# A change to a kernel

A Trainium2 kernel in raw Bass for eight cores. Each change is traced through the code before it is run; then its result is given, and at the end why.

## The inputs

From the reference program:

~~~python
D_MODEL = 2048
BATCH = 4
SEQ = 2048
DEPTH = 2
DEC_BATCH = 32
DEC_SEQ = 1
PAST_LEN = 16384
PAGE_SIZE = 128
N_HEADS = 16
KV_HEADS = 4
HEAD_DIM = 64
GROUP = N_HEADS // KV_HEADS
ATTN_W = N_HEADS * HEAD_DIM
KV_W = KV_HEADS * HEAD_DIM
WINDOW = 128
ATTN_SCALE = HEAD_DIM ** -0.5
NEG_INF = -1e30
N_BUCKETS = 32
MAX_DISTANCE = 128
CONV_W = D_MODEL // 4
CONV_K = 3
POOL_W = D_MODEL // 4
POOL_WINDOWS = (2, 4, 8, 16)
N_POOL_GROUPS = 4
POOL_GROUP = POOL_W // N_POOL_GROUPS
POOL_PREV = 15
IN_W = ATTN_W + 2 * KV_W + 3 * CONV_W + POOL_W
D_FF = 5632
DEEPNORM_ALPHA = (2 * DEPTH) ** 0.25
DEEPNORM_BETA = (8 * DEPTH) ** -0.25
LN_EPS = 1e-5
kernel_name = "hymba_swa_conv_pool_deepnorm_step"
def setup_inputs(seed: int = 0) -> dict:
    key = jax.random.key(seed)
    ks = jax.random.split(key, 24)
    nrm = lambda kk, shape, s=1.0: jax.random.normal(kk, shape, jnp.float32) * s
    wc = min(WINDOW, PAST_LEN)
    return {
        'x_prompt': nrm(ks[0], (BATCH, SEQ, D_MODEL)),
        'x_sample': nrm(ks[1], (DEC_BATCH, DEC_SEQ, D_MODEL)),
        'cache_k': nrm(ks[2], (DEPTH, DEC_BATCH, wc, KV_HEADS, HEAD_DIM)),
        'cache_v': nrm(ks[3], (DEPTH, DEC_BATCH, wc, KV_HEADS, HEAD_DIM)),
        'state_conv': nrm(ks[4], (DEPTH, DEC_BATCH, CONV_K - 1, CONV_W)),
        'state_pool': nrm(ks[5], (DEPTH, DEC_BATCH, POOL_PREV, POOL_W)),
        'state_ffn': nrm(ks[6], (DEPTH, DEC_BATCH, CONV_K - 1, 2 * D_FF)),
        'rel_table': nrm(ks[7], (N_BUCKETS, N_HEADS), 0.5),
        'w_in': nrm(ks[8], (DEPTH, D_MODEL, IN_W), D_MODEL ** -0.5),
        'conv_w': nrm(ks[9], (DEPTH, CONV_K, CONV_W), CONV_K ** -0.5),
        'pool_w': nrm(ks[10], (DEPTH, N_POOL_GROUPS, POOL_GROUP, POOL_GROUP), POOL_GROUP ** -0.5),
        'pool_scale': 1.0 + nrm(ks[11], (DEPTH, POOL_W), 0.1),
        'sinks': nrm(ks[12], (DEPTH, N_HEADS), 0.5),
        'w_o': nrm(ks[13], (DEPTH, D_MODEL, D_MODEL), D_MODEL ** -0.5 * DEEPNORM_BETA),
        'ln1_g': 1.0 + nrm(ks[14], (DEPTH, D_MODEL), 0.02),
        'ln1_b': nrm(ks[15], (DEPTH, D_MODEL), 0.02),
        'w_up': nrm(ks[16], (DEPTH, D_MODEL, 2 * D_FF), D_MODEL ** -0.5),
        'ffn_conv_w': nrm(ks[17], (DEPTH, CONV_K, 2 * D_FF), CONV_K ** -0.5),
        'w_down': nrm(ks[18], (DEPTH, D_FF, D_MODEL), D_FF ** -0.5 * DEEPNORM_BETA),
        'ln2_g': 1.0 + nrm(ks[19], (DEPTH, D_MODEL), 0.02),
        'ln2_b': nrm(ks[20], (DEPTH, D_MODEL), 0.02),
    }
~~~

## The kernel

This version passes the check below. Parts that the changes do not touch are left out, as marked.

~~~python
import collections
import contextlib
import math
import numpy as np
import concourse.bass as bass
import concourse.mybir as mybir
from concourse.bass_utils import run_bass_kernel_spmd
F32 = mybir.dt.float32
BF16 = mybir.dt.bfloat16
ALU = mybir.AluOpType
AF = mybir.ActivationFunctionType
AX = mybir.AxisListType
D = 2048
NCH = 16
SEQ = 2048
SHIFT = 34
NMS = (1024 + SHIFT, 1024 - SHIFT)
NS = 4
INW = 3584
DFF = 5632
NPAIR = DFF // 128
NFT = 2 * NPAIR
WIN = 128
ALPHA = 4.0 ** 0.25
SCALE = 64 ** -0.5
EPS = 1e-5
NEG = -1e30
ATTNW = 1024
JBS = [12, 12, 12, 8]
SLOTS = [list(range(0, 12)), [12, 13, 14, 15, 0, 1, 2, 3, 4, 5, 6, 7],
         [8, 9, 10, 11, 0, 1, 2, 3, 4, 5, 6, 7], [12, 13, 14, 15, 8, 9, 10, 11]]
Geo = collections.namedtuple("Geo", "H NM NP NT BASE XB GRP XLD KG")
def geometry(half):
    nm = NMS[half]
    h = 260 if half else 256
    nt = h + nm + NS
    if half:
        g0 = [(128, 512), (512, 896), (896, nt)]
        g1 = [(256, 512)] + g0[1:]
        return Geo(h, nm, h + nm, nt, 128, 0, [g0, g1], g0 + [(0, 128)], [[(0, 512)] + g0[1:], [(128, 512)] + g0[1:]])
    g = [(256, 640), (640, 1024), (1024, nt)]
    return Geo(h, nm, h + nm, nt, 256, 248, [g, g], g, [g, g])
GEO = (geometry(0), geometry(1))
XW = max(g.NT - g.BASE for g in GEO)
XTW = max(g.NT - g.XB for g in GEO)
XGW = [384, 384, max(g.NT - g.GRP[0][2][0] for g in GEO), 128]
NSLOT = 4
NFIRST = 4
class _Ins:
    __slots__ = ("eng", "fn", "deps", "dma", "sig", "val", "semi", "pos", "fsz")
    def __init__(self, eng, fn, dma):
        self.eng = eng
        self.fn = fn
        self.deps = set()
        self.dma = dma
        self.sig = False
        self.val = 0
        self.semi = -1
        self.pos = 0
        self.fsz = 0
class _Rec:
    def __getattr__(self, name):
        return lambda *a, **k: (name, a, k)
_REC = _Rec()
class Prog:
    ENGS = ("pe", "act", "dve", "pool", "sp")
    NDMA = 8
    def __init__(self, nc):
        self.nc = nc
        self.ins = []
        self.lastw = {}
        self.readers = {}
        self.dma_n = {e: 0 for e in self.ENGS}
        self.dma_hist = {e: [] for e in self.ENGS}
        self.npos = {e: 0 for e in self.ENGS}
    def add(self, eng, fn, reads=(), writes=(), dma=False):
        idx = len(self.ins)
        ins = _Ins(eng, fn(_REC), dma)
        psr = [r for r in reads if isinstance(r, tuple) and r[0] == "ps"]
        if psr:
            writes = list(writes) + psr
        for r in reads:
            w = self.lastw.get(r)
            if w is not None:
                ins.deps.add(w)
        for r in writes:
            w = self.lastw.get(r)
            if w is not None:
                ins.deps.add(w)
            rl = self.readers.get(r)
            if rl:
                ins.deps.update(rl)
        for r in reads:
            self.readers.setdefault(r, []).append(idx)
        for r in writes:
            self.lastw[r] = idx
            self.readers[r] = []
        if dma:
            n = self.dma_n[eng]
            self.dma_n[eng] = n + 1
            ins.semi = n % self.NDMA
            ins.val = 16 * (n // self.NDMA + 1)
            hist = self.dma_hist[eng]
            if n >= self.NDMA:
                ins.deps.add(hist[n - self.NDMA])
            hist.append(idx)
        ins.deps.discard(idx)
        ins.pos = self.npos[eng]
        self.npos[eng] += 1
        try:
            o_ = ins.fn[2].get("out")
            ins.fsz = o_.free_size() if o_ is not None else ins.fn[1][0].free_size()
        except Exception:
            ins.fsz = 0
        self.ins.append(ins)
        return idx
    def pe(self, fn, reads=(), writes=()):
        return self.add("pe", fn, reads, writes)
    def act(self, fn, reads=(), writes=()):
        return self.add("act", fn, reads, writes)
    def dve(self, fn, reads=(), writes=()):
        return self.add("dve", fn, reads, writes)
    def dma(self, eng, fn, reads=(), writes=()):
        return self.add(eng, fn, reads, writes, dma=True)
# ... lines 125 to 149 left out
    def self_hazard(self, ins, p):
        return ins.eng in ("dve", "act", "pool") and not p.dma and p.eng == ins.eng
    def run(self, engname, engobj, esem, dsem):
        waited = {}
# ... lines 154 to 179 left out
def emit(nc, flag, progs):
    ENGS = Prog.ENGS
    for p in progs:
        p.settle()
    with contextlib.ExitStack() as st:
        esem = {e: st.enter_context(nc.semaphore(f"es_{e}")) for e in ENGS}
        dsem = {e: [st.enter_context(nc.semaphore(f"ds_{e}{i}")) for i in range(Prog.NDMA)]
                for e in ENGS if any(p.dma_n[e] > 0 for p in progs)}
        block = st.enter_context(nc.Block())
        def both(name, eng):
            v = eng.value_load(flag, min_val=0, max_val=1)
            with eng.If(v == 0):
                progs[0].run(name, eng, esem, dsem)
            with eng.Else():
                progs[1].run(name, eng, esem, dsem)
        block.tensor(lambda e: both("pe", e))
        block.scalar(lambda e: both("act", e))
        block.vector(lambda e: both("dve", e))
        block.gpsimd(lambda e: both("pool", e))
        block.sync(lambda e: both("sp", e))
def fence(P, old, new):
    deps = []
    for o in old:
        w = P.lastw.get(o)
        if w is not None:
            deps.append(w)
        deps.extend(P.readers.get(o, ()))
    for n in new:
        P.readers.setdefault(n, []).extend(deps)
class Slabs:
    def __init__(self, P, tiles):
        self.P, self.tiles = P, tiles
        self.plan = []
        self.loaded = 0
        self.used = 0
        self.released = 0
    def load_next(self):
        i = self.loaded
        if i >= len(self.plan):
            return
        self.loaded += 1
        key, parts, nc_ = self.plan[i]
        t = self.tiles[i % NSLOT]
        for h, (ap, nk) in enumerate(parts):
            self.P.dma("pool", lambda e, t=t, ap=ap, h=h, nk=nk: e.dma_start(out=t[:, h * 2048:h * 2048 + nk * nc_], in_=ap),
                       writes=[("slab", i % NSLOT, h)])
    def get(self, key):
        i = self.used
        assert self.plan[i][0] == key, (self.plan[i][0], key)
        assert i < self.loaded
        self.used += 1
        _, parts, nc_ = self.plan[i]
        t = self.tiles[i % NSLOT]
        half = parts[0][1]
        def lhs(k, m):
            o = (k // half) * 2048 + (k % half) * nc_ + m * 128
            return t[:, o:o + 128], ("slab", i % NSLOT, k // half)
        def full(k):
            o = (k // half) * 2048 + (k % half) * nc_
            return t[:, o:o + nc_], ("slab", i % NSLOT, k // half)
        lhs.full = full
        return lhs
    def release(self):
        self.released += 1
        if self.loaded < self.released + NSLOT:
            self.load_next()
def build():
    nc = bass.Bass("TRN2", target_bir_lowering=False)
    def din(name, shape, dt=F32):
        return nc.dram_tensor(name, list(shape), dt, kind="ExternalInput").ap()
    def dout(name, shape):
        return nc.dram_tensor(name, list(shape), F32, kind="ExternalOutput").ap()
# ... lines 252 to 277 left out
    flag = nc.dram_tensor("flag", [1, 1], mybir.dt.int32, kind="ExternalInput").ap()
# ... lines 279 to 287 left out
    spill = nc.dram_tensor("spill", [128, NCH, XW], F32, kind="Internal").ap()
    st = contextlib.ExitStack()
    with st:
        def sb(name, shape, dt=F32):
            return st.enter_context(nc.sbuf_tensor(name, list(shape), dt))
# ... lines 293 to 296 left out
        SCW = 420
        NSCR = 6
# ... lines 299 to 320 left out
        rden = sb("rden", [128, 512])
        rstd_t = [sb(f"rstd{i}", [128, 384]) for i in range(2)]
        PSB = [st.enter_context(nc.psum_tensor(f"ps{i}", [128, 512], F32)) for i in range(8)]
        def program(half):
            geo = GEO[half]
            H, NP, NT, BASE, XB, GRP, XLD = geo.H, geo.NP, geo.NT, geo.BASE, geo.XB, geo.GRP, geo.XLD
            LB = (NT - 1) // 128
            P = Prog(nc)
            SM = Slabs(P, slab_t)
# ... lines 330 to 332 left out
            def overlay(names, shape, dt=F32):
# ... lines 334 to 345 left out
                v = v[:, 0:per]
                if len(shape) == 1:
                    return v
                letters = "abcdef"[:len(shape)]
                kw = {ch: s for ch, s in zip(letters, shape)}
                return v.rearrange("p (" + " ".join(letters) + ") -> p " + " ".join(letters), **kw)
# ... lines 352 to 365 left out
            NOV = 4
            NSA = NSCR + NOV
# ... lines 368 to 370 left out
            pst = overlay([("pst", g) for g in range(4)], [4, 75])
            ctr = {"ps": 0, "scr": 0, "scra": 0, "n": 0, "acc": 0.0, "ratio": 0.0, "ring": 4, "pool": (1, 3)}
            deferred = []
            side = []
            def ps_next():
                i = ctr["ps"] = (ctr["ps"] + 1) % ctr["ring"]
                return PSB[i], ("ps", i)
            def scr_next():
                i = ctr["scr"] % NSCR
                ctr["scr"] += 1
                return scr[i], ("scr", i)
            def scra_next():
                i = ctr["scra"] % NSA
                ctr["scra"] += 1
                return scra[i]
            def side_step():
                while side:
                    try:
                        next(side[0])
                        return
                    except StopIteration:
                        side.pop(0)
            def tick():
                ctr["n"] += 1
                while deferred and deferred[0][0] <= ctr["n"]:
                    deferred.pop(0)[1]()
                ctr["acc"] += ctr["ratio"]
                while ctr["acc"] >= 1.0:
                    ctr["acc"] -= 1.0
                    side_step()
            def drain():
                while side:
                    side_step()
                ctr["acc"] = 0.0
            def flush():
                while deferred:
                    deferred.pop(0)[1]()
            def defer(n, fn):
                deferred.append((ctr["n"] + n, fn))
                deferred.sort(key=lambda t: t[0])
            def blks(lo, hi):
                return range(lo // 128, (hi - 1) // 128 + 1)
            def Xr(c, lo, hi):
                return [("X", c, b) for b in blks(lo, hi)]
            def xTr(c, lo, hi):
                return [("xT", c, b) for b in blks(lo, hi)]
            def Hr(c, lo, hi):
                return [("H", c, b) for b in blks(lo, hi)]
            def Hap(c, lo, hi, p0=0, p1=128):
                return H_t[p0:p1, c, lo - BASE:hi - BASE]
            def xTap(c, lo, hi):
                return xT_t[:, c, lo - BASE:hi - BASE]
            def mm(ps, psr, sl, m, ks, rhs, lo, hi):
                nk = len(ks)
                for i, k in enumerate(ks):
                    lap, lres = sl(i, m)
                    rap, rres = rhs(k, lo, hi)
                    P.pe(lambda e, lap=lap, rap=rap, i=i: e.matmul(ps[:, 0:hi - lo], lhsT=lap, rhs=rap, start=(i == 0), stop=(i == nk - 1)),
                         reads=[lres] + rres, writes=[psr])
            def rhsX(k, lo, hi):
                return X_t[:, k, lo - XB:hi - XB], Xr(k, lo, hi)
            def rhsH(k, lo, hi):
                return Hap(k, lo, hi), Hr(k, lo, hi)
            K16 = list(range(16))
            def load(q, dst, src, res):
                P.dma(q, lambda e: e.dma_start(out=dst, in_=src), writes=res)
            def lnv(l, c, which):
                return lnp_s[:, c, l * 4 + which:l * 4 + which + 1]
            def lna(l, c, which):
                return lna_s[:, c, l * 4 + which:l * 4 + which + 1]
            TQ = [0, 1, 2, 3, 4, 5, 6, 7]
            for l in range(2):
                def wi(i):
                    return [(w_in[l, i, 0], 8), (w_in[l, i, 1], 8)]
# ... lines 445 to 465 left out
            def load_x(i, c0, c1):
                lo, hi = XLD[i]
                P.dma("pool", lambda e: e.dma_start(out=X_t[:, c0:c1, lo - XB:hi - XB], in_=xg[i][:, c0:c1, 0:hi - lo]),
                      writes=[r for c in range(c0, c1) for r in Xr(c, lo, hi)])
            for c in range(0, 16, 4):
# ... lines 471 to 496 left out
            def evict_q(t, ps, psr, lo, hi):
                P.act(lambda e: e.activation(out=Hap(t, lo, hi), in_=ps[:, 0:hi - lo], func=AF.Copy, scale=SCALE),
                      reads=[psr], writes=Hr(t, lo, hi))
            def q_tiles(sl, tiles, lo, hi):
                for i, t in enumerate(tiles):
                    ps, psr = ps_next()
                    mm(ps, psr, sl, i, K16, rhsX, lo, hi)
                    evict_q(t, ps, psr, lo, hi)
                    tick()
            HORD = [(2 * hf + jj, ab) for hf in range(2) for jj in range(2) for ab in range(2)]
            def attention(l):
                R0 = GRP[l][0][0]
                units = []
                for gp in range(2):
                    for q0 in range(R0, NP, 128):
                        units.append((gp, q0, min(128, NP - q0)))
                nu = len(units)
                def scores(u, hf):
                    gp, q0, nq = units[u]
# ... lines 516 to 554 left out
                    def cp(p1, o_ap, i_ap):
                        if ab == 0:
                            P.dve(lambda e: e.tensor_copy(out=o_ap, in_=i_ap), reads=[("ps", 6)], writes=[("PT", u % 2, ab)])
                        else:
                            P.act(lambda e: e.activation(out=o_ap, in_=i_ap, func=AF.Copy), reads=[("ps", 6)], writes=[("PT", u % 2, ab)])
# ... lines 560 to 584 left out
                def pv_out(u):
                    gp, q0, nq = units[u]
                    P.dve(lambda e: e.tensor_tensor(out=H_t[:, 4 * gp:4 * gp + 4, q0 - BASE:q0 - BASE + nq],
                                                    in0=PSB[7][:, 0:4 * nq].rearrange("p (j q) -> p j q", j=4),
                                                    in1=rden[:, 0:4 * nq].rearrange("p (j q) -> p j q", j=4), op=ALU.mult),
                          reads=[("ps", 7), "rden"], writes=[r for j in range(4) for r in Hr(4 * gp + j, q0, q0 + nq)])
# ... lines 591 to 717 left out
            def pool_tile(l, g, sl, mi):
# ... lines 719 to 721 left out
                for gi, (glo, hi) in enumerate(GRP[l]):
# ... lines 723 to 743 left out
                    lvl = 0
                    while sh < wsz:
                        nxt, nxtr = bufs[lvl % 2]
                        ext2 = ext - sh
                        P.add("pool", lambda e, nxt=nxt, cur=cur, ext2=ext2, sh=sh: e.tensor_tensor(
                            out=nxt[:, o - ext2:o + m], in0=cur[:, o - ext2:o + m], in1=cur[:, o - ext2 - sh:o + m - sh], op=ALU.add),
                            reads=[curr], writes=[nxtr])
# ... lines 751 to 753 left out
                    if not half and a == H:
                        oo = o + H - a
                        P.add("pool", lambda e, cur=cur: e.tensor_tensor(out=cur[:, oo:oo + 16], in0=cur[:, oo:oo + 16], in1=prat[:, g * 16:(g + 1) * 16], op=ALU.mult),
                              reads=["prat", curr], writes=[curr])
                    def fin(cur=cur, curr=curr, a0=a0, a0r=a0r, a=a, m=m, o=o):
                        P.dve(lambda e: e.scalar_tensor_tensor(out=Hap(12 + g, a, a + m), in0=cur[:, o:o + m], scalar=1.0 / wsz, in1=a0[:, o:o + m],
                                                               op0=ALU.mult, op1=ALU.subtract), reads=[curr, a0r], writes=Hr(12 + g, a, a + m))
                    def fin2(a=a, m=m):
                        ps2, ps2r = ps_next()
                        P.pe(lambda e: e.matmul(ps2[:, 0:m], lhsT=pw_s[:, l * 4 + g, :], rhs=Hap(12 + g, a, a + m), start=True, stop=True),
                             reads=["pw"] + Hr(12 + g, a, a + m), writes=[ps2r])
                        P.act(lambda e: e.activation(out=Hap(12 + g, a, a + m), in_=ps2[:, 0:m], func=AF.Copy, scale=psc_s[:, g, l:l + 1]),
                              reads=[ps2r, "psc"], writes=Hr(12 + g, a, a + m))
                    if hi != NT:
                        defer(2, fin)
                        defer(4, fin2)
                    tick()
                    if hi == NT:
                        so = 16 + NP - lo
                        P.dve(lambda e: e.tensor_copy(out=pst[:, g, 0:15], in_=a0[:, so - 15:so]), reads=[a0r], writes=[("pst", g)])
                        pv_ = pst[:, g, 15:75].rearrange("p (s r) -> p s r", r=15)
                        sv = stp[:, l, g, :].rearrange("p (s r) -> p s r", r=15)
                        P.dve(lambda e: e.tensor_copy(out=pv_[:, :, 0:14], in_=sv[:, :, 1:15]), reads=["stp"], writes=[("pst", g)])
                        P.dve(lambda e: e.tensor_copy(out=pv_[:, :, 14], in_=a0[:, so:so + 4]), reads=[a0r], writes=[("pst", g)])
                        ws_ = small[:, 72 + 4 * (g % 2):76 + 4 * (g % 2)]
                        wsr = ("sm2", g % 2)
                        P.dve(lambda e: e.tensor_reduce(out=ws_, in_=sv[:, :, (0 if wsz == 16 else 16 - wsz):15], axis=AX.X, op=ALU.add),
                              reads=["stp"], writes=[wsr])
                        P.dve(lambda e: e.tensor_tensor(out=ws_, in0=ws_, in1=a0[:, so:so + 4], op=ALU.add), reads=[a0r, wsr], writes=[wsr])
                        def fin3(a=a, m=m):
                            fin2(a, m + 4)
                        def fin1(fin=fin, a0=a0, a0r=a0r, a=a, m=m, so=so, ws_=ws_, wsr=wsr):
                            fin()
                            P.dve(lambda e: e.scalar_tensor_tensor(out=Hap(12 + g, NP, NT), in0=ws_, scalar=1.0 / wsz, in1=a0[:, so:so + 4], op0=ALU.mult, op1=ALU.subtract),
                                  reads=[a0r, wsr], writes=Hr(12 + g, NP, NT))
                        defer(2, fin1)
                        defer(4, fin3)
            def hscr(slot, n):
                return H_t[:, slot, :].bitcast(F32)[:, 0:n], Hr(slot, BASE, NT)
            def ln_tiles(which, gi, n):
                return hscr((14 if which == 0 else 6) + gi % 2, n) + (rstd_t[gi % 2][:, 0:n], [("rstd", gi % 2)])
            def ln_stats(l, which, gi, lag, final):
                lo, hi = GRP[l][gi]
                n = hi - lo
                bm = 4 + 2 * (gi % 2)
                bs = bm + 1
                s1, s1r, rstd, rr = ln_tiles(which, gi, n)
                while lag:
                    lag.pop(0)()
                P.pe(lambda e: e.matmul(PSB[bm][:, 0:n], lhsT=oned_f[:, :], rhs=s1, start=True, stop=True),
                     reads=s1r + ["oned_f"], writes=[("ps", bm)])
                P.act(lambda e: e.activation(out=rstd, in_=PSB[bm][:, 0:n], func=AF.Square), reads=[("ps", bm)], writes=rr)
                P.dve(lambda e: e.tensor_tensor(out=rstd, in0=PSB[bs][:, 0:n], in1=rstd, op=ALU.subtract), reads=[("ps", bs)] + rr, writes=rr)
                P.act(lambda e: e.activation(out=rstd, in_=rstd, func=AF.Ln, bias=eps_t[:, 0:1]), reads=rr + ["eps"], writes=rr)
                P.act(lambda e: e.activation(out=rstd, in_=rstd, func=AF.Exp, scale=-0.5), reads=rr, writes=rr)
                P.act(lambda e: e.activation(out=PSB[bs][:, 0:n], in_=rstd, func=AF.Copy), reads=rr, writes=[("ps", bs)])
                side.append(ln_norm(l, which, gi, final))
            def ln_norm(l, which, gi, final):
                lo, hi = GRP[l][gi]
                n = hi - lo
                bm = 4 + 2 * (gi % 2)
                bs = bm + 1
                _, _, rstd, rr = ln_tiles(which, gi, n)
                def sub(c):
                    P.dve(lambda e: e.tensor_tensor(out=xTap(c, lo, hi), in0=xTap(c, lo, hi), in1=PSB[bm][:, 0:n], op=ALU.subtract),
                          reads=[("ps", bm)] + xTr(c, lo, hi), writes=xTr(c, lo, hi))
                def mul(c, pool):
                    if pool:
                        P.add("pool", lambda e: e.tensor_tensor(out=xTap(c, lo, hi), in0=xTap(c, lo, hi), in1=rstd, op=ALU.mult),
                              reads=rr + xTr(c, lo, hi), writes=xTr(c, lo, hi))
                    else:
                        P.dve(lambda e: e.tensor_tensor(out=xTap(c, lo, hi), in0=xTap(c, lo, hi), in1=PSB[bs][:, 0:n], op=ALU.mult),
                              reads=[("ps", bs)] + xTr(c, lo, hi), writes=xTr(c, lo, hi))
                def aff(c):
                    if final:
                        P.act(lambda e: e.activation(out=xTap(c, lo, hi), in_=xTap(c, lo, hi), func=AF.Identity, scale=lnv(l, c, which), bias=lnv(l, c, which + 1)),
                              reads=["lnp"] + xTr(c, lo, hi), writes=xTr(c, lo, hi))
                    else:
                        P.act(lambda e: e.activation(out=X_t[:, c, lo - XB:hi - XB], in_=xTap(c, lo, hi), func=AF.Identity, scale=lnv(l, c, which), bias=lnv(l, c, which + 1)),
                              reads=["lnp"] + xTr(c, lo, hi), writes=Xr(c, lo, hi))
                sub(0)
                affq = []
                for c in range(16):
                    if c + 1 < 16:
                        sub(c + 1)
                    mul(c, c % 4 in ctr["pool"])
                    affq.append(c)
                    if len(affq) > 2:
                        aff(affq.pop(0))
                    if final and c % 4 == 3 and c > 3:
                        store_y(c // 4 - 1, lo, hi)
                    yield
                while affq:
                    aff(affq.pop(0))
                if final:
                    store_y(3, lo, hi)
                elif which == 2:
                    a = max(lo, GRP[1][0][0])
                    P.dma("sp", lambda e: e.dma_start(out=spill[:, :, a - BASE:hi - BASE], in_=xT_t[:, :, a - BASE:hi - BASE]),
                          reads=[r for c in range(16) for r in xTr(c, a, hi)], writes=[("spill", b) for b in blks(a, hi)])
            def store_y(q, lo, hi):
                a = max(lo, H)
                P.dma("sp", lambda e: e.dma_start(out=yT[:, 4 * q:4 * q + 4, a - H:hi - H], in_=xT_t[:, 4 * q:4 * q + 4, a - BASE:hi - BASE]),
                      reads=[r for c in range(4 * q, 4 * q + 4) for r in xTr(c, a, hi)], writes=[("o_y", lo, q)])
            def dense_ln(l, which, keys, ks, evac, final):
                sls = [SM.get(k) for k in keys]
                ng = len(GRP[l])
                ctr["pool"] = (1,)
                for gi, (lo, hi) in enumerate(GRP[l]):
                    n = hi - lo
                    bs = 5 + 2 * (gi % 2)
                    s1, s1r, _, _ = ln_tiles(which, gi, n)
                    ctr["ratio"] = (0.0, 1.2, 0.7)[gi]
                    lag = []
                    for m in range(16):
                        if m == 1:
                            drain()
                        ps, psr = ps_next()
                        mm(ps, psr, sls[m // 4], m % 4, ks, rhsH, lo, hi)
                        if gi == ng - 1 and m % 4 == 3:
                            SM.release()
                        evac(m, ps, psr, lo, hi)
                        sq, sqr = scr_next()
                        sqb = sq[:, :].bitcast(BF16)
                        P.act(lambda e, sqb=sqb, m=m, lo=lo, hi=hi, n=n: e.activation(out=sqb[:, 0:n], in_=xTap(m, lo, hi), func=AF.Square),
                              reads=xTr(m, lo, hi), writes=[sqr])
                        def ssm(sqb=sqb, sqr=sqr, m=m, n=n, bs=bs, lo=lo, hi=hi, s1=s1, s1r=s1r):
                            P.pe(lambda e: e.matmul(PSB[bs][:, 0:n], lhsT=oned_b[:, :], rhs=sqb[:, 0:n], start=(m == 0), stop=(m == 15)),
                                 reads=[sqr, "oned_b"], writes=[("ps", bs)])
                            if m == 1:
                                P.add("pool", lambda e: e.tensor_tensor(out=s1, in0=xTap(0, lo, hi), in1=xTap(1, lo, hi), op=ALU.add),
                                      reads=xTr(0, lo, hi) + xTr(1, lo, hi), writes=s1r)
                            elif m > 1:
                                P.add("pool", lambda e: e.tensor_tensor(out=s1, in0=s1, in1=xTap(m, lo, hi), op=ALU.add),
                                      reads=s1r + xTr(m, lo, hi), writes=s1r)
                        lag.append(ssm)
                        if len(lag) > 2:
                            lag.pop(0)()
                        tick()
                    if final and gi == ng - 1:
                        ctr["pool"] = (1, 3)
                        while side:
                            side_step()
                        ln_stats(l, which, gi, lag, final)
                    else:
                        defer(3, lambda gi=gi, lag=lag: ln_stats(l, which, gi, lag, final))
            def up(l, b, jj, sl, gi):
                pair = sum(JBS[:b]) + jj
                slot = SLOTS[b][jj]
                lo, hi = GRP[l][gi]
                glo = lo - 2
                m = min(hi, NP) - lo
                cvp = []
                for hv in range(2):
                    tix = pair + hv * NPAIR
                    fw = [fcw_s[:, tix, l * 3 + k:l * 3 + k + 1] for k in range(3)]
                    ps, psr = ps_next()
                    mm(ps, psr, sl, hv, K16, rhsX, glo, hi)
                    cvt, cvr = scr_next()
                    P.act(lambda e, cvt=cvt, ps=ps, fw=fw: e.activation(out=cvt[:, 0:m], in_=ps[:, 0:m], func=AF.Copy, scale=fw[0]),
                          reads=[psr, "fcw"], writes=[cvr])
                    for k in (1, 2):
                        P.dve(lambda e, cvt=cvt, ps=ps, fw=fw, k=k: e.scalar_tensor_tensor(
                            out=cvt[:, 0:m], in0=ps[:, k:k + m], scalar=fw[k], in1=cvt[:, 0:m], op0=ALU.mult, op1=ALU.add),
                            reads=[psr, "fcw", cvr], writes=[cvr])
                    if hi == NT:
                        so = NP - glo
                        fi = jj + hv * JBS[b]
                        P.act(lambda e, ps=ps, so=so, fi=fi: e.activation(out=fst[b % 2][:, fi, 0:6], in_=ps[:, so - 2:so + 4], func=AF.Copy),
                              reads=[psr], writes=[("fst", b % 2, fi)])
                    cvp.append((cvt, cvr))
                    tick()
                (cg, cgr), (cv_, cvr) = cvp
                P.act(lambda e: e.activation(out=cg[:, 0:m], in_=cg[:, 0:m], func=AF.Silu), reads=[cgr], writes=[cgr])
                P.dve(lambda e: e.tensor_tensor(out=Hap(slot, lo, lo + m), in0=cg[:, 0:m], in1=cv_[:, 0:m], op=ALU.mult),
                      reads=[cgr, cvr], writes=Hr(slot, lo, lo + m))
            def sample_ffn(l, b):
                JB = JBS[b]
                p0 = sum(JBS[:b])
                f_ = fst[b % 2]
                st_, str_ = scr_next()
                cs = st_[:, 0:96].rearrange("p (h t s) -> p h t s", h=2, s=4)
                t2 = st_[:, 128:224].rearrange("p (h t s) -> p h t s", h=2, s=4)
                fres = [("fst", b % 2, i) for i in range(2 * JB)]
                for hv in range(2):
                    t0 = p0 + hv * NPAIR
                    sv = stf[:, t0:t0 + JB, :].rearrange("p t (s r) -> p t r s", r=2)
                    wv = [fcw_s[:, t0:t0 + JB, l * 3 + k:l * 3 + k + 1].to_broadcast([128, JB, 4]) for k in range(3)]
                    us = f_[:, hv * JB:(hv + 1) * JB, 2:6]
                    c_ = cs[:, hv, 0:JB]
                    t_ = t2[:, hv, 0:JB]
                    P.dve(lambda e, c_=c_, sv=sv, wv=wv: e.tensor_tensor(out=c_, in0=sv[:, :, 0, :], in1=wv[0], op=ALU.mult), reads=["stf", "fcw"], writes=[str_])
                    P.dve(lambda e, t_=t_, sv=sv, wv=wv: e.tensor_tensor(out=t_, in0=sv[:, :, 1, :], in1=wv[1], op=ALU.mult), reads=["stf", "fcw"], writes=[str_])
                    P.dve(lambda e, c_=c_, t_=t_: e.tensor_tensor(out=c_, in0=c_, in1=t_, op=ALU.add), reads=[str_], writes=[str_])
                    P.dve(lambda e, t_=t_, us=us, wv=wv: e.tensor_tensor(out=t_, in0=us, in1=wv[2], op=ALU.mult), reads=fres + ["fcw"], writes=[str_])
                    P.dve(lambda e, c_=c_, t_=t_: e.tensor_tensor(out=c_, in0=c_, in1=t_, op=ALU.add), reads=[str_], writes=[str_])
                P.act(lambda e: e.activation(out=cs[:, 0, 0:JB], in_=cs[:, 0, 0:JB], func=AF.Silu), reads=[str_], writes=[str_])
                s0 = 0
                while s0 < JB:
                    s1 = s0
                    while s1 + 1 < JB and SLOTS[b][s1 + 1] == SLOTS[b][s1] + 1:
                        s1 += 1
                    a = SLOTS[b][s0]
                    nn = s1 - s0 + 1
                    P.dve(lambda e, s0=s0, nn=nn, a=a: e.tensor_tensor(out=H_t[:, a:a + nn, NP - BASE:NT - BASE], in0=cs[:, 0, s0:s0 + nn],
                                                                       in1=cs[:, 1, s0:s0 + nn], op=ALU.mult),
                          reads=[str_], writes=[r for c in range(a, a + nn) for r in Hr(c, NP, NT)])
                    s0 = s1 + 1
                P.dma("sp", lambda e: e.dma_start(out=ffnT[l, b, :, 0:2 * JB, :], in_=f_[:, 0:2 * JB, :]), reads=fres, writes=[("o_ffnT", l, b)])
            def layer(l):
                R0 = GRP[l][0][0]
                G = GRP[l]
                allov = [r for it in ov_items for r in it[2]]
                allxT = [("xT", c, b) for c in range(16) for b in range(1, 11)]
                def aux_loads():
                    gate = Xr(15, *XLD[-1]) if l == 0 else []
                    def gload(dst, src, res):
                        P.dma("sp", lambda e: e.dma_start(out=dst, in_=src), reads=gate, writes=res)
                    gload(Gt[:, 0:8, :], gtab[:, 0:8, :], [("G", 0)])
                    gload(dtab[0:64, :], dtab_d, ["dtab"])
                    if not half:
# ... lines 975 to 977 left out
                        P.dve(lambda e: e.memset(V0t[:, 1, :], 0.0), writes=[("V0", 1)])
                    load("pool", kcT[:, :, :, :], ckT[l], [("kcT", s) for s in range(NS)])
                    load("pool", veff[:, :, :], cvk[l], [("veff", s) for s in range(NS)])
                    P.dve(lambda e: e.memset(onerow[:, :], 1.0), writes=["onerow"])
                    if l == 0:
                        load("pool", pw_s[:, :, :], pool_w, ["pw"])
                        gload(cw_s[:, :, :], conv_w, ["cw"])
                        gload(psc_s[:, :, :], pool_scale, ["psc"])
                        gload(stc[:, :, :, :], s_conv, ["stc"])
                        gload(stp[:, :, :, :], s_pool, ["stp"])
                    gload(Gt[:, 8:16, :], gtab[:, 8:16, :], [("G", 1)])
                    if l == 0:
                        gload(lnp_s[:, :, :], lnp, ["lnp"])
                        gload(fcw_s[:, :, :], ffn_cw, ["fcw"])
                nfirst = 2 if l == 0 else 4
                qs = [SM.get(("in", l, i)) for i in range(nfirst)]
                for gi, (lo, hi) in enumerate(G):
                    if gi == 1:
                        while len(side) > 1:
                            side_step()
                    if gi == 2:
                        drain()
                        if l == 1:
                            fence(P, allxT, allov)
                    for i in range(nfirst):
                        q_tiles(qs[i], (2 * i, 2 * i + 1), lo, hi)
                        if gi == 2:
                            SM.release()
                aux_loads()
                KG = geo.KG[l]
                slk = SM.get(("in", l, 4))
                for c in range(2):
                    for lo, hi in KG:
                        n = hi - lo
                        ps, psr = ps_next()
                        mm(ps, psr, slk, c, K16, rhsX, lo, hi)
                        kr = [("K", c, b) for b in blks(lo, hi)]
                        if hi == NT:
                            kt, ktr = scr_next()
                            P.act(lambda e, kt=kt, ps=ps, n=n: e.activation(out=kt[:, 0:132], in_=ps[:, n - 132:n], func=AF.Copy), reads=[psr], writes=[ktr])
                            P.dma("sp", lambda e, kt=kt, c=c: e.dma_start(out=kpT[l, c], in_=kt[:, 0:132]), reads=[ktr], writes=[("o_kp", l, c)])
                        P.act(lambda e, ps=ps, lo=lo, hi=hi, n=n, c=c: e.activation(out=Kt[:, c, lo:hi], in_=ps[:, 0:n], func=AF.Copy),
                              reads=[psr], writes=kr)
# ... lines 1021 to 1026 left out
                for b in range(KG[0][0] // 128, LB + 1):
# ... lines 1028 to 1042 left out
                    if b < LB:
                        P.add("pool", lambda e, b=b: e.tensor_copy(out=V0t[:, b, :], in_=Vt[:, b, :]), reads=[("V", b)], writes=[("V0", b)])
                        P.add("pool", lambda e, b=b: e.memset(V0t[0:1, b, :], 0.0), writes=[("V0", b)])
                    tick()
                SM.release()
                ctr["ring"] = 3
                for s in range(NS):
                    P.dma("sp", lambda e, s=s: e.dma_start(out=veff[0:1, s, :], in_=Vt[NP % 128 + s:NP % 128 + s + 1, LB, :]), reads=[("V", LB)], writes=[("veff", s)])
                side.append(attention(l))
                nun = 2 * len(range(R0, NP, 128)) * 4 + 14
                nsteps = 0.85 * ((12 if l == 0 else 0) + 36 + 12)
                ctr["ratio"] = nun / nsteps
                def conv_pair(j):
                    i0 = 6 + 3 * (j // 2)
                    slA = SM.get(("in", l, i0))
                    slB = SM.get(("in", l, i0 + 1))
                    conv_tile(l, j, slA, slB, 0)
                    SM.release()
                    maybe_reload()
                    slC = SM.get(("in", l, i0 + 2))
                    conv_tile(l, j + 1, slC, slB, 1)
                    SM.release()
                    SM.release()
# ... lines 1066 to 1075 left out
                def reload(c):
                    b0, b1 = c * XW * 4, (c + 1) * XW * 4
                    old = [r for (o0, o1, rs) in ov_items if o0 < b1 and o1 > b0 for r in rs]
                    fence(P, old, xTr(c, R0, NT) + ([("xT", c, 1)] if R0 > 128 else []))
                    src = (xr if l == 0 else spill)[:, c, R0 - BASE:NT - BASE]
                    P.dma("sp", lambda e: e.dma_start(out=xTap(c, R0, NT), in_=src), reads=([("spill", b) for b in blks(R0, NT)] if l == 1 else []),
                          writes=xTr(c, R0, NT))
                    reloaded.append(c)
                def maybe_reload():
                    if not side:
                        while len(reloaded) < SCRA0 // (XW * 4):
                            reload(len(reloaded))
                def pool_pair(i):
                    sl = SM.get(("in", l, 12 + i))
                    for t in range(2):
                        pool_tile(l, 2 * i + t, sl, t)
                        maybe_reload()
                    SM.release()
# ... lines 1094 to 1096 left out
                conv_pair(2)
                drain()
                ctr["ratio"] = 0.0
                flush()
                maybe_reload()
                P.dma("sp", lambda e: e.dma_start(out=convT[l], in_=cst[:, :, :]), reads=[("cst", j) for j in range(4)], writes=[("o_conv", l)])
                P.dma("sp", lambda e: e.dma_start(out=poolT[l], in_=pst[:, :, :]), reads=[("pst", g) for g in range(4)], writes=[("o_pool", l)])
                while len(reloaded) < 16:
                    reload(len(reloaded))
                ctr["ring"] = 4
                for i in range(4):
                    sl = SM.get(("o", l, 1, i))
# ... lines 1109 to 1114 left out
                            P.dve(lambda e, ps=ps, lo=lo, hi=hi, m=m, sc=sc: e.scalar_tensor_tensor(
                                out=xTap(m, lo, hi), in0=xTap(m, lo, hi), scalar=sc, in1=ps[:, 0:hi - lo], op0=ALU.mult, op1=ALU.add),
                                reads=[psr, "lna"] + xTr(m, lo, hi), writes=xTr(m, lo, hi))
                            tick()
                    SM.release()
                P.dma("sp", lambda e: e.dma_start(out=stf[:, :, :], in_=s_ffn[l]), writes=["stf"])
                def ev_wo2(m, ps, psr, lo, hi):
                    if l == 0:
                        P.dve(lambda e: e.tensor_tensor(out=xTap(m, lo, hi), in0=xTap(m, lo, hi), in1=ps[:, 0:hi - lo], op=ALU.add),
                              reads=[psr] + xTr(m, lo, hi), writes=xTr(m, lo, hi))
                    else:
                        P.dve(lambda e: e.scalar_tensor_tensor(out=xTap(m, lo, hi), in0=ps[:, 0:hi - lo], scalar=lna(0, m, 3), in1=xTap(m, lo, hi),
                                                               op0=ALU.add, op1=ALU.add), reads=[psr, "lna"] + xTr(m, lo, hi), writes=xTr(m, lo, hi))
                dense_ln(l, 0, [("o", l, 0, i) for i in range(4)], list(range(8)), ev_wo2, False)
                pr = 0
                ahead = 0
                for b in range(4):
                    jj = ahead
                    if b == 0:
                        sls = [SM.get(("up", l, p)) for p in range(NFIRST)]
                        ctr["ratio"] = 1.9
                        ctr["pool"] = (0, 1, 3)
                        for gi in range(3):
                            if gi == 1:
                                while len(side) > 1:
                                    side_step()
                                ctr["ratio"] = 2.0
                            if gi == 2:
                                drain()
                                ctr["ratio"] = 0.0
                            for p in range(NFIRST):
                                up(l, 0, p, sls[p], gi)
                                if gi == 2:
                                    SM.release()
                        jj = NFIRST
                    for p in range(jj, JBS[b]):
                        sl = SM.get(("up", l, pr + p))
                        for gi in range(3):
                            up(l, b, p, sl, gi)
                        SM.release()
                    sample_ffn(l, b)
                    ahead = 0
                    if b < 3:
                        for p in range(2):
                            sl = SM.get(("up", l, pr + JBS[b] + p))
                            for gi in range(3):
                                up(l, b + 1, p, sl, gi)
                            SM.release()
                        ahead = 2
                        for i in range(8):
                            sl = SM.get(("dn", l, b, i))
                            for mi in range(2):
                                m = 2 * i + mi
                                for lo, hi in G:
                                    ps, psr = ps_next()
                                    mm(ps, psr, sl, mi, SLOTS[b], rhsH, lo, hi)
                                    if b == 0:
                                        P.dve(lambda e, ps=ps, lo=lo, hi=hi, m=m: e.scalar_tensor_tensor(
                                            out=xTap(m, lo, hi), in0=xTap(m, lo, hi), scalar=lna(l, m, 0), in1=ps[:, 0:hi - lo], op0=ALU.mult, op1=ALU.add),
                                            reads=[psr, "lna"] + xTr(m, lo, hi), writes=xTr(m, lo, hi))
                                    elif b == 1:
# ... lines 1176 to 1191 left out
                def ev_dn(m, ps, psr, lo, hi):
                    P.dve(lambda e: e.tensor_tensor(out=xTap(m, lo, hi), in0=xTap(m, lo, hi), in1=ps[:, 0:hi - lo], op=ALU.add),
                          reads=[psr] + xTr(m, lo, hi), writes=xTr(m, lo, hi))
                dense_ln(l, 2, [("dl", l, i) for i in range(4)], SLOTS[3], ev_dn, l == 1)
                ctr["ratio"] = 1.5
                ctr["pool"] = (1, 3)
                if l == 1:
                    drain()
            layer(0)
            layer(1)
# ... lines 1202 to 1205 left out
def _t5_bucket_np(n):
    n = np.asarray(n)
    max_exact = 16
    nf = np.maximum(n, 1).astype(np.float32)
    large = max_exact + (np.log(nf / np.float32(max_exact)) / np.float32(math.log(128 / max_exact))
                         * np.float32(32 - max_exact)).astype(np.int32)
    large = np.minimum(large, 31)
    return np.where(n < max_exact, n, large)
_CACHE = {}
def make_in_maps(x_prompt, x_sample, cache_k, cache_v, state_conv, state_pool, state_ffn,
# ... lines 1216 to 1237 left out
    def slabs(w, groups, kparts):
        out = []
        for tiles in groups:
            cols = np.concatenate([np.arange(t * 128, t * 128 + 128) for t in tiles])
            parts = []
            for ks in kparts:
                t = np.stack([w[k * 128:k * 128 + 128][:, cols] for k in ks], 1)
                parts.append(t.reshape(128, -1))
            out.append(np.stack(parts, 0))
        return np.stack(out, 0)
    def chan(a):
        return np.ascontiguousarray(a.reshape(a.shape[0], -1, 128).transpose(2, 1, 0))
# ... lines 1250 to 1258 left out
    GB, GC, HH, PI = 12, 16, 20, 24
# ... lines 1260 to 1283 left out
    def padded(a, w):
        out = np.zeros(a.shape[:2] + (w,), np.float32)
        out[:, :, 0:a.shape[2]] = a
        return out
    in_maps = []
    for c in range(8):
# ... lines 1290 to 1319 left out
        for i, w in enumerate(XGW):
            lo, hi = geo.XLD[i] if i < len(geo.XLD) else (0, 0)
            m[f"xg{i}"] = padded(xt[:, :, lo:hi], w)
        in_maps.append(m)
# ... lines 1324 to 1374 left out
def kernel(**inputs):
    if "nc" not in _CACHE:
        _CACHE["nc"] = build()
    nc = _CACHE["nc"]
    in_maps = make_in_maps(**inputs)
    res = run_bass_kernel_spmd(nc, in_maps, core_ids=list(range(8)))
    return assemble(res.results)
~~~

## The check

Each version is built for the chip and then run in the instruction-level simulator with its race detector on. The run must end, and the outputs must be finite and agree with the reference within bounds. A version can fail by a data race, a semaphore race, a deadlock, NaN or inf, wrong values, a read of memory that it has not written, or a refusal by the build. The simulator fills memory that was never written with NaN and refuses most reads of bytes that still belong to an earlier tile.

## Change 1, to the kernel above

~~~diff
--- before.py
+++ after.py
@@ -791,12 +791,12 @@
             def hscr(slot, n):
                 return H_t[:, slot, :].bitcast(F32)[:, 0:n], Hr(slot, BASE, NT)
             def ln_tiles(which, gi, n):
-                return hscr((14 if which == 0 else 6) + gi % 2, n) + (rstd_t[gi % 2][:, 0:n], [("rstd", gi % 2)])
+                return hscr((14 if which == 0 else 6) + gi % 2, n) + (hscr(12 if which == 0 else 0, n) if gi == 0 else (rstd_t[gi % 2][:, 0:n], [("rstd", gi % 2)]))
             def ln_stats(l, which, gi, lag, final):
                 lo, hi = GRP[l][gi]
                 n = hi - lo
-                bm = 4 + 2 * (gi % 2)
-                bs = bm + 1
+                bm = (4, 6, 4)[gi]
+                bs = (5, 7, 3)[gi]
                 s1, s1r, rstd, rr = ln_tiles(which, gi, n)
                 while lag:
                     lag.pop(0)()
@@ -811,8 +811,8 @@
             def ln_norm(l, which, gi, final):
                 lo, hi = GRP[l][gi]
                 n = hi - lo
-                bm = 4 + 2 * (gi % 2)
-                bs = bm + 1
+                bm = (4, 6, 4)[gi]
+                bs = (5, 7, 3)[gi]
                 _, _, rstd, rr = ln_tiles(which, gi, n)
                 def sub(c):
                     P.dve(lambda e: e.tensor_tensor(out=xTap(c, lo, hi), in0=xTap(c, lo, hi), in1=PSB[bm][:, 0:n], op=ALU.subtract),
@@ -858,16 +858,16 @@
             def dense_ln(l, which, keys, ks, evac, final):
                 sls = [SM.get(k) for k in keys]
                 ng = len(GRP[l])
-                ctr["pool"] = (1,)
+                ctr["pool"] = (1, 3)
                 for gi, (lo, hi) in enumerate(GRP[l]):
                     n = hi - lo
-                    bs = 5 + 2 * (gi % 2)
+                    bs = (5, 7, 3)[gi]
+                    if gi == 2:
+                        ctr["ring"] = 3
                     s1, s1r, _, _ = ln_tiles(which, gi, n)
-                    ctr["ratio"] = (0.0, 1.2, 0.7)[gi]
+                    ctr["ratio"] = (0.0, 0.85, 0.95)[gi]
                     lag = []
                     for m in range(16):
-                        if m == 1:
-                            drain()
                         ps, psr = ps_next()
                         mm(ps, psr, sls[m // 4], m % 4, ks, rhsH, lo, hi)
                         if gi == ng - 1 and m % 4 == 3:
@@ -887,16 +887,20 @@
                                 P.add("pool", lambda e: e.tensor_tensor(out=s1, in0=s1, in1=xTap(m, lo, hi), op=ALU.add),
                                       reads=s1r + xTr(m, lo, hi), writes=s1r)
                         lag.append(ssm)
-                        if len(lag) > 2:
+                        if len(lag) > 3:
                             lag.pop(0)()
                         tick()
+                    if gi == ng - 1:
+                        while len(side) > 1:
+                            side_step()
                     if final and gi == ng - 1:
-                        ctr["pool"] = (1, 3)
-                        while side:
-                            side_step()
                         ln_stats(l, which, gi, lag, final)
                     else:
-                        defer(3, lambda gi=gi, lag=lag: ln_stats(l, which, gi, lag, final))
+                        def rest(lag=lag):
+                            while lag:
+                                lag.pop(0)()
+                        defer(2, rest)
+                        defer(5, lambda gi=gi, lag=lag: ln_stats(l, which, gi, lag, final))
             def up(l, b, jj, sl, gi):
                 pair = sum(JBS[:b]) + jj
                 slot = SLOTS[b][jj]
@@ -997,6 +1001,7 @@
                             side_step()
                     if gi == 2:
                         drain()
+                        ctr["ring"] = 4
                         if l == 1:
                             fence(P, allxT, allov)
                     for i in range(nfirst):
@@ -1132,16 +1137,17 @@
                     jj = ahead
                     if b == 0:
                         sls = [SM.get(("up", l, p)) for p in range(NFIRST)]
-                        ctr["ratio"] = 1.9
+                        ctr["ratio"] = 1.6
                         ctr["pool"] = (0, 1, 3)
                         for gi in range(3):
                             if gi == 1:
                                 while len(side) > 1:
                                     side_step()
-                                ctr["ratio"] = 2.0
+                                ctr["ratio"] = 1.7
                             if gi == 2:
                                 drain()
                                 ctr["ratio"] = 0.0
+                                ctr["ring"] = 4
                             for p in range(NFIRST):
                                 up(l, 0, p, sls[p], gi)
                                 if gi == 2:
@@ -1152,7 +1158,10 @@
                         for gi in range(3):
                             up(l, b, p, sl, gi)
                         SM.release()
-                    sample_ffn(l, b)
+                    if b < 3:
+                        sample_ffn(l, b)
+                    else:
+                        defer(8, lambda: sample_ffn(l, 3))
                     ahead = 0
                     if b < 3:
                         for p in range(2):
~~~

### Trace

1. Hunks in order.
 - `ln_tiles`: for gi 0, rstd moves to H slot 12 (which 0) or slot 0 (which 2). Groups 1 and 2 keep `rstd_t[1]` and `rstd_t[0]`.
 - `ln_stats`, `ln_norm`: bm = (4,6,4), bs = (5,7,3).
 - `dense_ln` head: pool (1,3), the same bs triple, ring 3 from gi 2, new ratios, and the `drain()` at m == 1 removed.
 - `dense_ln` tail: lag depth 3, `while len(side) > 1` after the last group, `rest` at +2 ticks and `ln_stats` at +5.
 - `layer`: ring back to 4 at gi 2 of the q loop and at gi 2 of the first up loop, with lower ratios.
 - `sample_ffn(l, 3)` deferred by 8 ticks.

2. Shapes. Half 0: H 256, NP 1314, NT 1318, BASE 256, row 1062. Half 1: NP 1250, NT 1254, BASE 128, row 1126. XW is therefore 1126. If H_t rows are XW wide in bf16, as `bitcast(F32)` and the scratch use suggest, a row is 2252 bytes, a multiple of 4. The largest n is 384, so 1536 bytes fit. `hscr(..) + hscr(..)` is a four-item tuple (ap, list, ap, list), matching the unpacking. The new rstd is SBUF, so the pool `mul` may read it. Its resource list covers the whole slot row.

3. Is slot 12 live in which 0? The dense call reads `list(range(8))`, s1 sits in 14 and 15, and the pool mixer's `fin2` writes to 12+g were emitted by the `flush()` before w_o. The k 8..15 half of w_o precedes dense_ln in program order, and `add` takes the readers into `deps` at the write. The following up block writes `SLOTS[0]` = 0..11. Slot 12 returns only in block 1, after the gi 2 `drain()`. Free.

4. Is slot 0 live in which 2? ks is `SLOTS[3]` = 12..15, 8..11; s1 is in 6 and 7. Blocks 0..2 have finished their down matmuls. Layer 1's `evict_q` then writes slot 0 on its first tile. Norm 0 must be complete by then; step 6 decides that.

5. Deferred timing at the end of a group. The m = 15 tick precedes both `defer` calls. Next group: m = 0 is tick 1, m = 1 is tick 2 (`rest`), m = 4 is tick 5 (`ln_stats`). The new group's ssm(0) pops at m = 3 on another bank, and ssm(1) pops at m = 4, just before the old `ln_stats`. Could that ssm(1) overwrite s1 still needed? For gi 2 it writes slot 14 (or 6), while `ln_stats(1)` reads 15 (or 7). `ln_stats(0)` read slot 14 at tick 5 of gi 1. Distinct.

6. Generator lifetimes without the m == 1 drain. Norm 0 joins `side` at tick 5 of gi 1, and about 12 ticks at 0.85 give about 10 steps. Norm 1 joins at tick 5 of gi 2. After m = 15 of gi 2, `while len(side) > 1` ends only with norm 0 exhausted (StopIteration) and popped, so its last affines (and its spill or `store_y`) are emitted by then. At most norm 1 stays. Thus slot 0 is finished before layer 1's `evict_q`, and X of group 0 is written before `up` or `q_tiles` reads it.

7. Bank 4 is reused by gi 2. `ln_stats(2)` writes it with a PE matmul. The last reader, norm 0's `sub`, was emitted before by step 6, and `("ps", 4)` reads are also recorded as writes, so the matmul depends on it. On the final path `ln_stats` is called directly, after the same loop. Closed.

8. Bank 3 as bs of gi 2. Ring 3 is set before any `ps_next` of that group: if the counter is 3, (3+1)%3 = 1, so only 0..2 come out. The last ring use of bank 3 in gi 1 had its `evac` emitted at once, and ssm(0) with `start=True` comes at m = 3, ordered by `("ps", 3)`. Norm 0 meanwhile reads bank 5 and norm 1 bank 7, which the gi 2 sums no longer touch. The Trainium skill says a first matmul clears has_written bits of its own bank only, so the interleaved ring groups in 0..2 do not disturb bank 3.

9. When does bank 3 rejoin the ring? Norm 2 reads it until exhausted. After which 0, ring = 4 follows `drain()` at gi 2 of up. After layer 0's which 2, it follows `drain()` at gi 2 of layer 1's q loop. Has norm 2 been appended by then? Up gi 0 has 4 × 2 = 8 ticks and layer 1's q gi 0 has 4 × 2 = 8, both more than 5. Yes. Attention later sets ring 3, after the drain. After the last layer nothing asks the ring again.

10. Reads of X in the following groups. Before gi 1, `side` is [norm 1, norm 2] at most; the loop leaves norm 2, so norm 1's writes precede gi 1's reads. Up reads from lo-2, which reaches only the completed group. Gi 2 is preceded by `drain()`. Good for q as well.

11. Does layer 1's `evict_q` destroy s1 of group 2 in slot 6 before the delayed `ln_stats` reads it? `rest` at tick 2 follows tile 1 and completes s1; `ln_stats(2)` at tick 5 follows tile 4. Tile 6, the first writer of slot 6, comes two tiles after it. Slot 7 held s1 of gi 1, read in gi 2. The margin is tiles 5 only, but the order is right and the WAR dependency is recorded on `Hr`.

12. Scratch rotation, 6 tiles. In mid-group three squares are in `lag` plus the new one: 4. Across a boundary: 3 old plus 2 new before `rest` at tick 2: 5. Into `up`, hv 0 and hv 1 take one each before tick 2: 5 again. `sample_ffn` takes one at tick 8 while lag holds squares 5, 6, 7: 4. No square is overwritten before its ssm is emitted.

13. Deferred `sample_ffn(l, 3)`. It fires after m = 7 of gi 0. It writes slots 12..15 and 8..11 at NP..NT, read first in gi 2, at tick 33 or later. Scratch slots 0, 6, 7 are not in that set. `fst[1]`, `stf` and `fcw` are not rewritten before it: the next `stf` load is in layer 1. The closure captures that layer's `l` and a literal 3. In layer 1 it also fires within dense_ln, so nothing is dropped.

14. Final layer: deferred items of gi 0 and 1 all fire within gi 1 and gi 2. The rest of norm 1 and all of norm 2 are emitted by the last `drain()`, with the `store_y` calls still due.

15. Deadlock: every new dependency points to an earlier index in one program order, as `add` builds it. `settle` and most of `run` are not printed, so how waits are pruned is not seen; the change uses only the same resource names.

16. Weighing: no fault found. The riskiest new access is bank 3 serving as the gi 2 sum and rstd bank while the ring circulates; `ctr["ring"] = 3` before it and `drain()` before `ctr["ring"] = 4` close it. The tightest lifetime is slot 6 in step 11, closed by the 5-tick defer falling before tile 6. The forecast is that this version passes.

Verdict before the run: it passes the check (chance of passing: 90 in 100).

### Result

The version passed the check. It also gave the right result on a Trainium2 chip.

## Why change 1 passed

A near version produced NaN or inf:

~~~text
NonfiniteError: scr1 has 75 nan elements, 0.1992984693877551%
~~~

From that version to this one:

~~~diff
--- before.py
+++ after.py
@@ -897,4 +897,8 @@
                         ln_stats(l, which, gi, lag, final)
                     else:
+                        def rest(lag=lag):
+                            while lag:
+                                lag.pop(0)()
+                        defer(2, rest)
                         defer(5, lambda gi=gi, lag=lag: ln_stats(l, which, gi, lag, final))
             def up(l, b, jj, sl, gi):
~~~

The tight place is the six-tile scratch rotation, `NSCR = 6`. After `m = 15`, `if len(lag) > 3` leaves the squares of m = 13, 14 and 15 unconsumed, while `ln_stats` comes five ticks later. `defer(2, rest)` consumes them after only two new tiles: 3 + 2 = 5.

In the near version the first `lag.pop(0)()` for them is inside `ln_stats` at tick 5. Each `up` tick takes one tile, so 3 + 5 = 8 tiles are wanted. The fourth and fifth new tiles reuse the slots of squares 13 and 14. `add` records dependencies in emission order, so a sum emitted late is simply ordered behind the overwriting.

The message fits: 75 elements at 0.1992984693877551% means 37632 = 128 × 294, and 294 is the last group's width in half 0 (1318 − 1024). There `cvt` writes fp32 and `sqb` rereads those bytes as bf16. Low halves are nearly random, so about 1/512, or 0.195%, decode as nonfinite. The message names `scr1` but not the reader, which is likely `ssm` after the first `up` tiles. Inside `dense_ln` the same reuse would give finite wrong sums; no message shows that. The deciding rule comes from the code: a rotated tile must be read, in program order, before its index comes round again.

The trace in hindsight. The forecast was right. Step 12 decided it: 3 old plus 2 new makes 5 of 6 tiles, both across a group boundary and into `up`, with `rest` at tick 2 as the closing event. Step 16 ranked bank 3 and slot 6 as the riskiest places and left out the scratch rotation, where the near version broke. The row width of `H_t` in step 2 was inferred, since its allocation is left out, and step 15 rested on the unprinted `settle` and most of `run`. The pass settles both for this version; the reported chip result supports it too.

To carry over. When a change lengthens a queue of deferred readers of rotated scratch tiles, count the tiles taken by whatever code runs before the last deferred read, in the next group and in the next phase, against the rotation length. Dependencies recorded in emission order do not restore a value that was overwritten before its reader was emitted.
